# A change to a kernel

A Trainium2 kernel in raw Bass. Each change is traced through the code before it is run; then its result is given, and at the end why.

## The inputs

From the reference program:

~~~python
D_MODEL = 1024
BATCH = 1
SEQ = 512
DEPTH = 2
DEC_BATCH = 8
DEC_SEQ = 4
PAST_LEN = 256
PAGE_SIZE = 128
N_A = DEPTH // 2
N_B = DEPTH - N_A
RWKV_HEAD = 64
RWKV_H = D_MODEL // RWKV_HEAD
LORA_DECAY = 64
LORA_A = 64
LORA_V = 32
LORA_G = 160
GN_EPS = 64e-5
N_HEADS = 16
HEAD_DIM = 64
N_KV = 4
GROUP = N_HEADS // N_KV
CMP_STRIDE = 16
CMP_LEN = 2 * CMP_STRIDE
CMP_HID = 2 * HEAD_DIM
SEL_BLOCK = 64
N_SEL = 16
WINDOW = 512
Q_BLOCK = 64
QROW_BUDGET = 256
D_FF = 2816
RMS_EPS = 1e-6
NEG_INF = -1e30
FORCED_SCORE = 1e4
kernel_name = 'yoco_rwkv7_nsa_macaron_step'
RWKV_PARAMS = ('rw_mu', 'rw_w_rkv', 'rw_w0', 'rw_w1', 'rw_w2', 'rw_a0', 'rw_a1', 'rw_a2',
               'rw_g1', 'rw_g2', 'rw_k_k', 'rw_k_a', 'rw_r_k', 'rw_lnx_w', 'rw_lnx_b', 'rw_w_o')
~~~

The reference program's inputs, by name, type and shape:

~~~text
x_prompt: float32 [1, 512, 1024]
x_sample: float32 [8, 4, 1024]
cache_cs: float32 [20, 128, 4, 4, 64]
cache_win: float32 [8, 256, 2, 4, 64]
state_shift: float32 [1, 8, 1024]
state_wkv: float32 [1, 8, 16, 64, 64]
page_table: int32 [8, 2]
norm_g: float32 [2, 3, 1024]
ffn_w_in: float32 [2, 2, 1024, 5632]
ffn_w_out: float32 [2, 2, 2816, 1024]
rw_mu: float32 [1, 6, 1024]
rw_w_rkv: float32 [1, 3, 1024, 1024]
rw_w0: float32 [1, 1024]
rw_w1: float32 [1, 1024, 64]
rw_w2: float32 [1, 64, 1024]
rw_a0: float32 [1, 1024]
rw_a1: float32 [1, 1024, 64]
rw_a2: float32 [1, 64, 1024]
rw_g1: float32 [1, 1024, 160]
rw_g2: float32 [1, 160, 1024]
rw_k_k: float32 [1, 1024]
rw_k_a: float32 [1, 1024]
rw_r_k: float32 [1, 16, 64]
rw_lnx_w: float32 [1, 1024]
rw_lnx_b: float32 [1, 1024]
rw_w_o: float32 [1, 1024, 1024]
rw_v0: float32 [0, 1024]
rw_v1: float32 [0, 1024, 32]
rw_v2: float32 [0, 32, 1024]
kv_norm_g: float32 [1024]
kv_w: float32 [1024, 1536]
cmp_pos: float32 [2, 32, 64]
cmp_w1: float32 [2, 2048, 128]
cmp_w2: float32 [2, 128, 64]
b_w_in: float32 [1, 1024, 1072]
b_w_o: float32 [1, 1024, 1024]
final_g: float32 [1024]
~~~

## The kernel

This version passes the check below. Parts that the changes do not touch are left out, as marked.

~~~python
import math
from contextlib import ExitStack
import numpy as np
import concourse.bass as bass
from concourse import mybir
F32 = mybir.dt.float32
F32R = mybir.dt.float32r
I32 = mybir.dt.int32
ALU = mybir.AluOpType
ACT = mybir.ActivationFunctionType
AX = mybir.AxisListType.X
P = 128
D = 1024
DT = D // P
SEQ, DEC_B, DEC_T = 512, 8, 4
TOK = SEQ + DEC_B * DEC_T
HALF = TOK // 2
DFF = 2816
FT = DFF // P
FT_IN = (6, 6, 6, 4)
# ... lines 21 to 30 left out
SLOT = DT * TOK
RAW = 2 * D
EV = DT + 1
# ... lines 34 to 36 left out
WH = 6 * SLOT
WL = WH + 2 * RAW
FFN_END = WL + 2 * RAW
XR = 3 * SLOT
QTR = 4 * P
# ... lines 42 to 56 left out
ARENA = 10 * SLOT
# ... lines 58 to 73 left out
STAGES, IN_SLOTS, _k, _ks, _n = {}, {}, 0, 0, 0
def _stages(*stages):
    global _k, _ks, _n
    for name, pairs, split in stages:
        STAGES[name] = (_k, pairs, _ks if split else None)
        IN_SLOTS[name] = _n
# ... lines 80 to 93 left out
def end_of(name):
    return STAGES[name][0] + STAGES[name][1]
# ... lines 96 to 138 left out
    own = t // DEC_T == s // DEC_T
# ... lines 140 to 178 left out
        self.engine, self.sem, self.n = engine, sem, 0
    def do(self, instruction):
        instruction.then_inc(self.sem, 1)
        self.n += 1
        return self.n
    def wait(self, n=None):
        self.engine.wait_ge(self.sem, self.n if n is None else n)
def program(nc, I, O):
    with ExitStack() as ctx:
        def sb(name, shape, dt=F32):
            return ctx.enter_context(nc.sbuf_tensor(name, shape, dt))
        def sem(name):
            return ctx.enter_context(nc.semaphore(name))
        base = -(-nc.sbuf_base // 32) * 32
        arena = sb("arena", [P, ARENA])
        raw = sb("raw", [P, 2, RAW])
# ... lines 195 to 203 left out
        ring_h, ring_l = split_at("ring_h", WH, 7 * QTR), split_at("ring_l", WL, 7 * QTR)
        wh, wl = split_at("wh", WH, 2, RAW), split_at("wl", WL, 2, RAW)
        const = sb("const", [P, C_ALL])
        sg = sb("sg", [P, 2, TOK])
# ... lines 208 to 210 left out
        rr = sb("rr", [P, TOK])
# ... lines 212 to 216 left out
        pst = ctx.enter_context(nc.psum_tensor("banks", [P, 8, 512], F32))
        def ar(off, *shape, p0=0, p1=P):
# ... lines 219 to 226 left out
            elif len(shape) == 4:
                v = v.rearrange("p (a b c d) -> p a b c d", a=shape[0], b=shape[1], c=shape[2])
            return v
# ... lines 230 to 243 stand in the diff
            if f % 2:
                return 2 * j + part
            return [(x, p) for n in range(5) for x, p in ((n, 0), (n - 1, 1)) if 0 <= x < 4].index((j, part))
        def stage_waits(engine, f, j):
            if j >= len(XSTG[f]):
                engine.wait_ge(xop_split, 8 * f + order_of(f, j - len(XSTG[f]), 1) + 1)
# ... lines 250 to 256 left out
        def halves(ap):
            return ap.rearrange("p (h c) -> p h c", h=2)
# ... lines 259 to 311 left out
        landed = [sem("slot0_landed"), sem("slot1_landed")]
        multiplied = [sem("slot0_multiplied"), sem("slot1_multiplied")]
        taken = [sem("set0_taken"), sem("set1_taken")]
        w_hi = [sem("slot0_high"), sem("slot1_high")]
        w_split = [sem("slot0_split"), sem("slot1_split")]
        gate_done = [sem("gate0_done"), sem("gate1_done")]
# ... lines 318 to 324 stand in the diff
        acc_step, xh_done, xn_split, rr_ready = sem("acc_step"), sem("xh_done"), sem("xn_split"), sem("rr_ready")
        gate_scaled = [sem("gate0_scaled"), sem("gate1_scaled")]
# ... lines 327 to 371 left out
        def _(sp):
            def stream(name, src):
                k0, n, _ = STAGES[name]
                with sp.Fori(0, n) as i:
                    for s in range(2):
                        sp.wait_ge(multiplied[s], i + k0)
                        sp.dma_start(raw[:, s, :], src[bass.ds(2 * i + s, 1)].rearrange("o p c -> p (o c)"))\
                            .then_inc(landed[s], 16)
# ... lines 380 to 409 stand in the diff
                for c in "ABCD":
                    a = tiles_before(f"in{c}{f}")
                    stream_split(f"in{c}{f}", I["w_in"][f, a:a + FT_IN["ABCD".index(c)]],
                                 after=after if c == "A" else None)
                    stream_split(f"out{c}{f}", I["w_out"][f], a * P)
            for part in range(4):
                sp.dma_start(hT[:, 2 * part:2 * part + 2], I["x"][:, 2 * part:2 * part + 2])\
                    .then_inc(x_in[part], 16)
# ... lines 418 to 436 left out
        def _(pe):
# ... lines 438 to 441 left out
            def take_split(s, k, ks):
                pe.wait_ge(w_split[s], ks + 1)
                pe.wait_ge(taken[s], k)
            def norm(n, bank=0):
                if n == 0:
                    pe.wait_ge(const_in, 16)
                pe.wait_ge(acc_step, EV * (n + 1))
                for half in range(2):
                    last = mm(pst[:, bank + half, 0:HALF], ones, acc[:, half * HALF:(half + 1) * HALF],
                              start=True, stop=True)
                last.then_inc(sum_done, 1)
# ... lines 453 to 469 left out
            def split_stage(name, ah, al, ready=None, n=None):
                k0, pairs, ks = STAGES[name]
# ... lines 472 to 483 left out
            def eighth(bank, quarter, f, b, js, start, stop):
                for j in js:
                    w = slice((4 * quarter + j) * P, (4 * quarter + j + 1) * P)
                    xh_j, xl_j = xop_h[f][j][:, b, :], xop_l[f][j][:, b, :]
                    for wt, x, first, last in ((ring_h, xh_j, start and j == 0, False), (ring_h, xl_j, False, False),
# ... lines 489 to 534 stand in the diff
            def out_stage(name):
                k0, pairs, ks = STAGES[name]
                f, tiles, hidden = int(name[-1]), FT_IN["ABCD".index(name[3])], hidden_before(name)
                def tile(s, ft):
                    return times(4 * s, s, ft, hh[f][:, ft, :], hl[f][:, ft, :], ft == 0, ft == tiles - 1)
                for x in range(2):
                    pe.wait_ge(hid_done[x], hidden + tiles // 2 - 1)
# ... lines 542 to 1053 left out
        def _(act):
            def split(name, i, s):
                k0, _, ks = STAGES[name]
                cols = cols_of(name)
                act.wait_ge(landed[s], (i + k0) * 16 + 16)
                act.wait_ge(multiplied[s], i + k0)
                act.activation(wh[:, s, 0:cols], raw[:, s, 0:cols], ACT.Copy).then_inc(w_hi[s], 1)
            def pipeline(name, finish, following=None, after=None, begun=False, unroll=False):
                pairs = STAGES[name][1]
                def pair(i, begun=False):
                    if not begun:
                        split(name, i, 1)
                    finish(i, 0)
                    split(name, i + 1, 0)
                    finish(i, 1)
                if begun:
                    pair(0, True)
                if unroll:
                    for i in range(1 if begun else 0, pairs - 1):
                        pair(i)
                else:
                    with act.Fori(1 if begun else 0, pairs - 1) as i:
                        pair(i)
                split(name, pairs - 1, 1)
                finish(pairs - 1, 0)
                if following:
                    following()
# ... lines 1081 to 1102 stand in the diff
                act.activation(wh[:, s, 0:cols_of(name)], raw[:, s, 0:cols_of(name)], ACT.Copy).then_inc(w_hi[s], 1)
            def high(q, t, dst):
                act.activation(dst[:, t, :], hT[:, t, :], ACT.Copy, scale=par(q, t)).then_inc(xh_done, 1)
            def operands(f, q, j):
                stage_waits(act, f, j)
                x = staged(f, j)
                for t, out in ((2 * j, x[:, 0:8:7, :]), (2 * j + 1, x[:, 1:3, :])):
                    act.activation(out, halves(hT[:, t, :]), ACT.Copy, scale=par(q, t)).then_inc(xg_done, 1)
                act.wait_ge(xg_done, 8 * f + 2 * j + 2)
                act.activation(xop_h[f][j][:, 0:3, :], x[:, 0:3, :], ACT.Copy).then_inc(xop_hi, 1)
            def operand_sums(f, j):
                act.wait_ge(xt_done, 4 * f + j + 1)
                act.activation(xop_h[f][j][:, 3:7, :], staged(f, j)[:, 3:7, :], ACT.Copy).then_inc(xop_hi, 1)
# ... lines 1116 to 1127 left out
            def operands_of(name, n, f, q):
                k0 = STAGES[name][0]
                def finish(i, s):
                    j = 2 * i + s
                    act.wait_ge(taken[s], i + k0 + 1)
# ... lines 1133 to 1135 left out
                    operand_sums(f, j)
                return finish
            def norm(n, bank=0):
# ... lines 1139 to 1144 stand in the diff
                def tail(t):
                    s = t % 2
                    act.wait_ge(hid_ready[s], hidden + t // 2 + 1)
# ... lines 1148 to 1181 stand in the diff
                for x, c in enumerate("ABCD"):
                    out, k = f"out{c}{f}", end_of(f"out{c}{f}")
                    in_stage(f"in{c}{f}", out, before if c == "A" else None)
                    if c == "D":
# ... lines 1186 to 1194 stand in the diff
                act.wait_ge(filled[b], seen[b])
# ... lines 1196 to 1201 left out
            for j in range(4):
# ... lines 1203 to 1213 stand in the diff
            ffn(0, 1, before=0)
            norm(1)
            for n, (fn, out) in enumerate(((ACT.Tanh, sg[0:64, 0, :]), (ACT.Copy, sg[0:64, 1, :]),
# ... lines 1217 to 1221 left out
                act.activation(halves(out), pst[0:m, 2 * n:2 * n + 2, 0:HALF], fn).then_inc(lora_act, 1)
# ... lines 1223 to 1230 left out
            k0, pairs, _ = STAGES["v"]
# ... lines 1232 to 1308 left out
            act.activation(halves(gn_rows), empty(0)[32:48, :, 0:HALF], ACT.Sqrt, bias=eps[32:48, 1:2],
                           scale=1.0 / HD).then_inc(emptied[0], 1)
            act.wait_ge(wkv_out, 32)
# ... lines 1312 to 1320 stand in the diff
            for n in range(2 * pairs):
                s = n % 2
                act.wait_ge(multiplied[s], k0 + n // 2 + 1)
                for m in range(2):
                    ins = act.activation(halves(kvT[:, 2 * n + m, :]), bank2(4 * s + 2 * m), ACT.Copy)
                ins.then_inc(taken[s], 1)
# ... lines 1327 to 1355 left out
            for n in range(10):
# ... lines 1357 to 1361 left out
                    dst, m = v_new[:, n - 8, :], 32
# ... lines 1363 to 1375 stand in the diff
                if n == 1:
                    norm(4, 4)
# ... lines 1378 to 1435 left out
            split("bo", 0, 0)
            act.wait_ge(o_taken, DT + 4)
# ... lines 1438 to 1445 stand in the diff
        def _(dve):
            own = Steps(dve, dve_step)
            do = own.do
            def split(name, i, s):
                ks = STAGES[name][2]
                cols = cols_of(name)
                dve.wait_ge(w_hi[s], i + ks + 1)
                dve.tensor_tensor(wl[:, s, 0:cols], raw[:, s, 0:cols], wh[:, s, 0:cols].bitcast(F32), ALU.subtract)\
                   .then_inc(w_split[s], 1)
            def pipeline(name, finish, following=None, after=None, begun=False, unroll=False):
                pairs = STAGES[name][1]
                def pair(i, begun=False):
                    if not begun:
                        split(name, i, 1)
                    finish(i, 0)
                    split(name, i + 1, 0)
                    finish(i, 1)
                if begun:
                    pair(0, True)
                if unroll:
                    for i in range(1 if begun else 0, pairs - 1):
                        pair(i)
                else:
                    with dve.Fori(1 if begun else 0, pairs - 1) as i:
                        pair(i)
                split(name, pairs - 1, 1)
                finish(pairs - 1, 0)
                if following:
                    following()
# ... lines 1475 to 1492 stand in the diff
                dve.tensor_tensor(xop_l[f][j][:, c, :], staged(f, j)[:, c, :],
                                  xop_h[f][j][:, c, :].bitcast(F32), ALU.subtract).then_inc(xop_split, 1)
            def clear(n):
                if n:
                    dve.wait_ge(sum_done, n)
                dve.memset(acc[:], 0.0).then_inc(acc_step, 1)
# ... lines 1499 to 1511 left out
            def norm(n, q, last=False):
                inverse_root(n)
                for ft in range(DT):
                    ins = dve.scalar_tensor_tensor(out=xn[:, ft, :], in0=hT[:, ft, :], scalar=par(q, ft),
                                                   in1=rr[:], op0=ALU.mult, op1=ALU.mult)
                    if last:
                        ins.then_inc(y_done, 1)
                if not last:
                    ins.then_inc(xn_done, 1)
            def in_stage(name, out, before=None):
                f, slots = int(name[-1]), 2 * STAGES[name][1]
                k0, hidden = STAGES[name][0], hidden_before(name)
                def tail(t):
                    s = t % 2
                    dve.wait_ge(hid_hi[s], hidden + t // 2 + 1)
                    dve.tensor_tensor(hl[f][:, t, :], sg[:, s, :], hh[f][:, t, :].bitcast(F32), ALU.subtract)\
# ... lines 1528 to 1564 stand in the diff
                    out, rooted = f"out{c}{f}", 16 * f + 4 * x
                    in_stage(f"in{c}{f}", out, before if c == "A" else None)
                    if c == "D":
                        clear(n)
                        pipeline(out, add(out, 1, 0.5, n, scaled, rooted=rooted), following, begun=True,
# ... lines 1570 to 1577 stand in the diff
                    dve.wait_ge(multiplied[s], i + (k0 + 1))
# ... lines 1579 to 1616 left out
            do(dve.tensor_scalar(const[:, C_PAR + 21 * 8:C_PAR + 22 * 8],
                                 const[:, C_PAR + Q_KA * 8:C_PAR + Q_KA * 8 + 8], -1.0, 1.0, ALU.mult, ALU.add))
# ... lines 1619 to 1630 stand in the diff
            ffn(0, 1, before=lambda: inverse_root(0))
# ... lines 1632 to 1815 left out
            for ft in range(DT):
# ... lines 1817 to 1819 left out
                dve.tensor_tensor(halves(t_r[:, ft, :]), halves(t_r[:, ft, :]), buf, ALU.mult)\
                   .then_inc(emptied[b], 1)
            clear(2)
# ... lines 1823 to 1832 stand in the diff
            ffn(1, 3, before=second_root)
            norm(3, Q_KVN)
# ... lines 1835 to 1845 left out
            dve.wait_ge(vt_ev, 10)
# ... lines 1847 to 1860 stand in the diff
                s = n % 2
                if n + 1 < 2 * pairs:
# ... lines 1863 to 1866 left out
                dve.wait_ge(multiplied[s], k0 + n // 2 + 1)
# ... lines 1868 to 1987 left out
            for ft in range(DT):
                dve.wait_ge(oh_done, ft + 1)
# ... lines 1990 to 1997 stand in the diff
        def _(pool):
            own = Steps(pool, pool_step)
            def operand_sums(f, j):
                x = staged(f, j)
                b11, b21, b22, t1, t2, t3, t4, b12 = (x[:, n, :] for n in range(8))
                pool.wait_ge(xg_done, 8 * f + 2 * j + 1)
                pool.tensor_tensor(t1, b12, b11, ALU.subtract).then_inc(t_step, 1)
                pool.wait_ge(xg_done, 8 * f + 2 * j + 2)
                pool.wait_ge(t_step, 8 * f + 2 * j + 1)
                pool.tensor_tensor(t2, b22, t1, ALU.subtract).then_inc(t_step, 1)
                pool.tensor_tensor(t3, b22, b12, ALU.subtract)
                pool.wait_ge(t_step, 8 * f + 2 * j + 2)
                pool.tensor_tensor(t4, b21, t2, ALU.subtract).then_inc(xt_done, 1)
            def weight_sums(name):
# ... lines 2012 to 2031 stand in the diff
                operand_sums(0, j)
            weight_sums("inA0")
# ... lines 2034 to 2039 left out
                .then_inc(win_out, 16)
# ... lines 2041 to 2047 stand in the diff
            pool.wait_ge(shifts_done, 1)
# ... lines 2049 to 2067 left out
            for ft in range(DT):
# ... lines 2069 to 2073 left out
                                             UU[0:32, o:o + 64].unsqueeze(1).to_broadcast([32, DEC_B, HD]), seq,
                                             ALU.mult)
                ins.then_inc(um_u_ready, 1)
            pool.wait_ge(wkv_ready, DT)
            pool.dma_start(O["s_wkv"], s0T).then_inc(wkv_out, 16)
            for j in range(4):
# ... lines 2080 to 2086 stand in the diff
            pool.wait_ge(multiplied[0], k)
            pool.wait_ge(multiplied[1], k)
# ... lines 2089 to 2112 left out
            pool.wait_ge(taken[1], k)
# ... lines 2114 to 2119 left out
            pool.wait_ge(vt_ev, 10)
            for b in range(DEC_B):
                pool.dma_start(O["s_winv"][b, PAST - DEC_T:PAST, :], v_new[DEC_T * b:DEC_T * b + DEC_T, 1, :])\
                    .then_inc(win_out, 16)
            for j in range(4):
# ... lines 2125 to 2131 stand in the diff
            pool.wait_ge(multiplied[1], k)
            pool.dma_start(wgt, I["w_gate"]).then_inc(gate_w_in, 16)
            pool.wait_ge(rr_ready, 5)
            pool.memset(sg[:].rearrange("p a b -> p (a b)")[:, 0:1024], 0.0).then_inc(qbd_zero, 1)
# ... lines 2136 to 2146 left out
            for S in range(PAIRS):
# ... lines 2148 to 2162 left out
                        .then_inc(caches_in, 16)
                if S == DEC_B * NPG:
                    sample_gates()
            pool.dma_start(vwin_c, I["win_v"].rearrange("b (g p) c -> p (b g) c", g=NPG)).then_inc(vwin_in, 16)
            for j in range(4):
                operand_sums(3, j)
            for c in "ABCD":
                weight_sums(f"in{c}3")
def tiles_of(w, group):
    k, n = w.shape[-2:]
    lead = w.shape[:-2]
# ... lines 2174 to 2232 left out
    for name, shape in _OUTS.items():
# ... lines 2234 to 2249 left out
~~~

## The check

Each version is built for the chip and then run in the instruction-level simulator with its race detector on. The run must end, and the outputs must be finite and agree with the reference within bounds. A version can fail by a data race, a semaphore race, a deadlock, NaN or inf, wrong values, a read of memory that it has not written, or a refusal by the build. The simulator fills memory that was never written with NaN and refuses most reads of bytes that still belong to an earlier tile.

## Change 1, to the kernel above

~~~diff
--- before.py
+++ after.py
@@ -230,14 +230,17 @@
         hT, xn = ar(H0, DT, TOK), ar(XN, DT, TOK)
         sums_w = ar(SUMS, 4 * QTR)
         up = [ar(WH + 7 * QTR, HALF), ar(WL + 7 * QTR, HALF)]
+        up_both = arena[:, WH + 7 * QTR:WH + 7 * QTR + 4 * RAW].rearrange("p (h c) -> p h c", h=2)[:, :, 0:HALF]
         def raw_part(s, g, half):
             return raw[:, s, :].rearrange("p (g j h c) -> p g h j c", g=2, h=2, c=P)[:, g, half]
         def quarters(ap):
-            n = ap.shape[1] // QTR
-            return ap.rearrange("p (j c) -> p j c", c=P) if n == 1 else ap.rearrange("p (h j c) -> p h j c", h=n, c=P)
-        RAW_PARTS = ((slice(0, 2 * QTR),
-                      lambda s: raw[:, s, 0:D].rearrange("p (j h c) -> p h j c", h=2, c=P)),
-                     (slice(2 * QTR, 3 * QTR), lambda s: raw_part(s, 1, 1)))
+            return ap.rearrange("p (j c) -> p j c", c=P)
+        def weight_part(s, e):
+            return {0: lambda: raw_part(s, 0, 0), 3: lambda: raw_part(s, 0, 1), 5: lambda: raw_part(s, 1, 1)}.get(
+                e, lambda: quarters(sums_w[:, QTR * SUM_AT[e]:QTR * (SUM_AT[e] + 1)]))()
+        SUM_AT = {1: 0, 2: 1, 4: 2, 6: 3}
+        def ring_part(ring, e):
+            return quarters(ring[:, QTR * e:QTR * (e + 1)])
         def staged(f, j):
             return ar(XSTG[f][j % len(XSTG[f])], 8, HALF)
         def order_of(f, j, part):
@@ -318,7 +321,8 @@
         hid_hi = [sem("hidden0_high"), sem("hidden1_high")]
         hid_done = [sem("hidden0_done"), sem("hidden1_done")]
         eighth_done, snap, up_done = sem("eighth_done"), sem("snap"), sem("up_done")
-        sums, sums_hi, sums_split = sem("sums"), sem("sums_high"), sem("sums_split")
+        pool_sums, dve_sums, part_hi, part_split = (
+            sem("pool_sums"), sem("dve_sums"), sem("part_high"), sem("part_split"))
         hid_ready = [sem("hidden0_ready"), sem("hidden1_ready")]
         xg_done, xt_done, xop_hi, xop_split = sem("xg_done"), sem("xt_done"), sem("xop_high"), sem("xop_split")
         t_step = sem("t_step")
@@ -380,30 +384,19 @@
             def stream_split(name, src, c0=0, after=None, free=None):
                 k0, n, ks = STAGES[name]
                 cols = cols_of(name)
-                slots, is_in = IN_SLOTS[name], name.startswith("in")
-                alone = after or free or is_in
                 def one(i, s):
                     sp.wait_ge(w_split[s], i + ks)
-                    if is_in and slots + 2 * i:
-                        sp.wait_ge(sums, 4 * i + 2 * (slots + s) - 2)
-                    elif not is_in:
-                        sp.wait_ge(sums, 2 * (slots + s) - 2)
                     sp.dma_start(raw[:, s, 0:cols],
                                  src[bass.ds(2 * i + s, 1)].rearrange("o p c -> p (o c)")[:, c0:c0 + cols])\
                         .then_inc(landed[s], 16)
-                if alone:
+                if after or free:
                     for s in range(2):
                         if after:
                             sp.wait_ge(multiplied[s], end_of(after))
-                        elif free and s == 1:
+                        elif s == 1:
                             free()
                         one(0, s)
-                if is_in:
-                    for i in range(1, n):
-                        for s in range(2):
-                            one(i, s)
-                    return
-                with sp.Fori(1 if alone else 0, n) as i:
+                with sp.Fori(1 if after or free else 0, n) as i:
                     for s in range(2):
                         one(i, s)
             def stream_ffn(f, after=None):
@@ -489,46 +482,68 @@
                                                (ring_l, xh_j, False, stop and j == 3)):
                         ins = mm(pst[:, bank, 0:HALF], wt[:, w], x, start=first, stop=last, skip_group_check=True)
                 return ins
-            def in_slot(name, i, s, fresh=False, n=None):
+            def in_slot(name, i, s, fresh=False, n=None, opens=False):
                 f = int(name[-1])
                 k0, _, ks = STAGES[name]
                 slot = IN_SLOTS[name] + s
-                x_bank, y_bank, w_bank, z_bank = range(4 * s, 4 * s + 4)
-                take_split(s, i + k0, i + ks)
+                x_bank, w_bank, y_bank, z_bank = range(4 * s, 4 * s + 4)
+                def part(e):
+                    pe.wait_ge(part_split, i * 12 + (6 * slot + min(e, 5) + 1))
+                def snapped(x):
+                    pe.wait_ge(snap, i * 8 + (4 * slot + x))
+                pe.wait_ge(taken[s], i + k0)
                 if s == 1 and n is not None:
                     pe.wait_ge(root_done, n + 1)
+                part(0)
+                if opens:
+                    pe.wait_ge(xop_split, 8 * f + 1)
+                    for bank in (y_bank, z_bank):
+                        eighth(bank, 0, f, 0, [0], True, True)
                 if fresh:
                     for j in range(3):
                         pe.wait_ge(xop_split, 8 * f + order_of(f, j, 0) + 1)
-                        eighth(y_bank, 1, f, 1, [j], True, True)
                         eighth(x_bank, 0, f, 0, [j], True, True)
+                    part(1)
+                    for j in range(3):
                         pe.wait_ge(xop_split, 8 * f + order_of(f, j, 1) + 1)
-                        eighth(w_bank, 2, f, 6, [j], True, True)
+                        eighth(w_bank, 1, f, 5, [j], True, True)
                     pe.wait_ge(xop_split, 8 * f + order_of(f, 3, 0) + 1)
-                    eighth(y_bank, 1, f, 1, [3], True, True)
                     eighth(x_bank, 0, f, 0, [3], True, True).then_inc(eighth_done, 1)
-                    pe.wait_ge(xop_split, 8 * f + 8)
-                    eighth(w_bank, 2, f, 6, [3], True, True).then_inc(eighth_done, 1)
+                    part(3)
+                    snapped(1)
+                    eighth(y_bank, 3, f, 1, range(4), False, True)
+                    pe.wait_ge(xop_split, 8 * f + order_of(f, 3, 1) + 1)
+                    eighth(w_bank, 1, f, 5, [3], True, True).then_inc(eighth_done, 1)
+                    part(2)
+                    eighth(x_bank, 2, f, 4, range(4), False, True).then_inc(eighth_done, 1)
+                    if n is not None:
+                        norm(n, 4)
+                    snapped(3)
+                    part(4)
+                    eighth(x_bank, 4, f, 3, [0], False, True).then_inc(eighth_done, 1)
+                    eighth(x_bank, 4, f, 3, [1, 2, 3], False, True).then_inc(eighth_done, 1)
                 else:
-                    eighth(y_bank, 1, f, 1, range(4), True, True)
                     eighth(x_bank, 0, f, 0, range(4), True, True).then_inc(eighth_done, 1)
-                    eighth(w_bank, 2, f, 6, range(4), True, True).then_inc(eighth_done, 1)
-                pe.wait_ge(sums_split, i * 4 + (2 * slot + 1))
-                pe.wait_ge(snap, i * 8 + (4 * slot + 1))
-                eighth(x_bank, 3, f, 4, range(4), False, True).then_inc(eighth_done, 1)
-                if s == 0 and n is not None:
-                    norm(n, 4)
-                eighth(z_bank, 4, f, 3, range(4), True, True).then_inc(eighth_done, 1)
-                pe.wait_ge(snap, i * 8 + (4 * slot + 2))
-                eighth(x_bank, 5, f, 5, range(4), False, True).then_inc(eighth_done, 1)
-                pe.wait_ge(sums_split, i * 4 + (2 * slot + 2))
-                pe.wait_ge(snap, i * 8 + (4 * slot + 3))
+                    part(1)
+                    eighth(w_bank, 1, f, 5, range(4), True, True).then_inc(eighth_done, 1)
+                    part(2)
+                    snapped(1)
+                    eighth(x_bank, 2, f, 4, range(4), False, True).then_inc(eighth_done, 1)
+                    part(3)
+                    eighth(y_bank, 3, f, 1, range(4), False, True).then_inc(eighth_done, 1)
+                    part(4)
+                    snapped(3)
+                    eighth(x_bank, 4, f, 3, range(4), False, True).then_inc(eighth_done, 1)
+                pe.wait_ge(w_split[s], i + (ks + 1))
+                eighth(w_bank, 5, f, 6, range(4), False, True).then_inc(eighth_done, 1)
+                part(6)
+                snapped(4)
                 eighth(z_bank, 6, f, 2, range(4), False, True).then_inc(multiplied[s], 1)
             def in_stage(name, fresh=False, n=None):
                 pairs = STAGES[name][1]
                 if fresh:
                     for s in range(2):
-                        in_slot(name, 0, s, s == 0, n)
+                        in_slot(name, 0, s, s == 0, n, True)
                 with pe.Fori(1 if fresh else 0, pairs) as i:
                     for s in range(2):
                         in_slot(name, i, s)
@@ -1081,22 +1096,17 @@
                 finish(pairs - 1, 1)
                 if after:
                     after()
-            def weights_a(name, t, used=None):
-                k0, s = STAGES[name][0], t % 2
-                act.wait_ge(landed[s], (k0 + t // 2) * 16 + 16)
+            def weights(name, t, e, used=None):
+                k0, n, s = STAGES[name][0], IN_SLOTS[name] + t, t % 2
+                if e in (0, 3, 5):
+                    act.wait_ge(landed[s], (k0 + t // 2) * 16 + 16)
+                elif e in (1, 4):
+                    act.wait_ge(pool_sums, 2 * n + (1 if e == 1 else 2))
+                else:
+                    act.wait_ge(dve_sums, 2 * n + (1 if e == 2 else 2))
                 if used:
                     used()
-                for c, part in RAW_PARTS:
-                    ins = act.activation(quarters(ring_h[:, c]), part(s), ACT.Copy)
-                ins.then_inc(w_hi[s], 1)
-            def weights_s(name, t, used=lambda g: None):
-                n = IN_SLOTS[name] + t
-                act.wait_ge(sums, 2 * n + 1)
-                used(1)
-                act.activation(ring_h[:, 3 * QTR:6 * QTR], sums_w[:, 0:3 * QTR], ACT.Copy).then_inc(sums_hi, 1)
-                act.wait_ge(sums, 2 * n + 2)
-                used(2)
-                act.activation(ring_h[:, 6 * QTR:7 * QTR], sums_w[:, 3 * QTR:4 * QTR], ACT.Copy).then_inc(sums_hi, 1)
+                act.activation(ring_part(ring_h, e), weight_part(s, e), ACT.Copy).then_inc(part_hi, 1)
             def out_weights(name, s):
                 k0 = STAGES[name][0]
                 act.wait_ge(landed[s], k0 * 16 + 16)
@@ -1139,6 +1149,13 @@
                 act.wait_ge(sum_done, n + 1)
                 act.activation(halves(rr[:]), bank2(bank), ACT.Sqrt, bias=eps[:, 0:1], scale=1.0 / D)\
                    .then_inc(root_done, 1)
+            def first_weights(name, k=None):
+                def some(es, s):
+                    def go():
+                        for e in es:
+                            weights(name, 0, e, (lambda: act.wait_ge(multiplied[s], k)) if k is not None else None)
+                    return go
+                return some(range(4), 0), some(range(4, 7), 1)
             def in_stage(name, out, n=None):
                 f, slots = int(name[-1]), 2 * STAGES[name][1]
                 k0, hidden = STAGES[name][0], hidden_before(name)
@@ -1148,34 +1165,42 @@
                     act.activation(hh[f][:, t, :], sg[:, s, :], ACT.Copy).then_inc(hid_hi[s], 1)
                 for t in range(slots):
                     s, k = t % 2, IN_SLOTS[name] + t
-                    x, z = pst[:, 4 * s, 0:HALF], pst[:, 4 * s + 3, 0:HALF]
+                    x, w, y, z = (pst[:, 4 * s + n, 0:HALF] for n in range(4))
+                    def following(e):
+                        if t + 1 < slots:
+                            weights(name, t + 1, e)
+                        elif e == 1:
+                            out_weights(out, 0)
+                        elif e == 5:
+                            out_weights(out, 1)
+                    act.wait_ge(eighth_done, 6 * k + 1)
+                    act.activation(y, x, ACT.Copy).then_inc(snap, 1)
+                    following(0)
+                    if t == 0 and n is not None:
+                        act.wait_ge(acc_step, EV * (n + 1))
                     if hidden + t // 2:
                         act.wait_ge(hid_done[s], hidden + t // 2)
+                    act.wait_ge(eighth_done, 6 * k + 2)
+                    act.activation(sg[:, s, 0:HALF], w, ACT.Copy).then_inc(snap, 1)
+                    following(1)
+                    act.wait_ge(eighth_done, 6 * k + 3)
+                    act.wait_ge(snap, 4 * k + 2)
+                    act.activation(w, x, ACT.Copy).then_inc(snap, 1)
                     if t == 0 and n is not None:
-                        act.wait_ge(acc_step, EV * (n + 1))
-                    act.wait_ge(eighth_done, 5 * k + 1)
-                    act.activation(sg[:, s, 0:HALF], x, ACT.Copy).then_inc(snap, 1)
+                        norm(n, 4)
                     if t:
                         tail(t - 1)
-                    act.wait_ge(eighth_done, 5 * k + 2)
-                    if t + 1 < slots:
-                        weights_a(name, t + 1)
-                    else:
-                        out_weights(out, 0)
-                    act.wait_ge(eighth_done, 5 * k + 3)
-                    act.activation(sg[:, s, HALF:TOK], x, ACT.Copy).then_inc(snap, 1)
-                    if t == 0 and n is not None:
-                        norm(n, 4)
-                    act.wait_ge(eighth_done, 5 * k + 4)
-                    act.activation(up[1], z, ACT.Copy).then_inc(snap, 1)
-                    act.wait_ge(eighth_done, 5 * k + 5)
-                    act.activation(up[0], x, ACT.Copy).then_inc(snap, 1)
-                    if t + 1 < slots:
-                        weights_s(name, t + 1, lambda g, k=k, s=s, m=k0 + t // 2 + 1:
-                                  act.wait_ge(eighth_done, 5 * k + 5) if g == 1 else act.wait_ge(multiplied[s], m))
-                    else:
-                        out_weights(out, 1)
-                    act.wait_ge(gate_scaled[s], hidden + t // 2 + 1)
+                    following(2)
+                    act.wait_ge(eighth_done, 6 * k + 4)
+                    following(3)
+                    act.wait_ge(eighth_done, 6 * k + 5)
+                    act.activation(z, x, ACT.Copy).then_inc(snap, 1)
+                    following(4)
+                    act.wait_ge(eighth_done, 6 * k + 6)
+                    following(5)
+                    act.wait_ge(multiplied[s], k0 + t // 2 + 1)
+                    following(6)
+                    act.wait_ge(taken[s], k0 + t // 2 + 1)
                     act.activation(sg[:, s, :], sg[:, s, :], ACT.Silu).then_inc(gate_done[s], 1)
                 tail(slots - 1)
             def ffn(f, n, following=None, before=None, scaled=None):
@@ -1186,9 +1211,7 @@
                         pipeline(out, squares(out, n, scaled), following, begun=True, unroll=scaled is not None)
                     else:
                         nxt = f"in{'ABCD'[x + 1]}{f}"
-                        pipeline(out, lambda i, s: None,
-                                 lambda: weights_a(nxt, 0, lambda: act.wait_ge(multiplied[0], k)),
-                                 lambda: weights_s(nxt, 0, lambda g: act.wait_ge(multiplied[1], k)), begun=True)
+                        pipeline(out, lambda i, s: None, *first_weights(nxt, k), begun=True)
             seen = [0, 0, 0, 0]
             def empty(b):
                 seen[b] += 1
@@ -1203,11 +1226,12 @@
                 act.wait_ge(x_in[j], 16)
                 operands(0, Q_G00, j)
                 if j == 1:
-                    weights_a("inA0", 0)
+                    weights("inA0", 0, 0)
                 if j:
                     operand_sums(0, j - 1)
             operand_sums(0, 3)
-            weights_s("inA0", 0)
+            for e in range(1, 7):
+                weights("inA0", 0, e)
             for ft in range(DT):
                 square(0, ft, ft % 2)
             act.wait_ge(const_in, 16)
@@ -1312,9 +1336,9 @@
             finish = operands_of("wo", 2, 1, Q_G02)
             for n in range(4):
                 if n == 3:
-                    weights_a("inA1", 0)
+                    first_weights("inA1")[0]()
                 finish(n // 2, n % 2)
-            weights_s("inA1", 0)
+            first_weights("inA1")[1]()
             ffn(1, 3, before=2)
             norm(3)
             k0, pairs, _ = STAGES["kv"]
@@ -1363,13 +1387,14 @@
                 act.activation(dst, pst[0:m, b, 0:256], ACT.Copy).then_inc(vt_ev, 1)
             act.wait_ge(kv_out, 16)
             act.wait_ge(keys_kept, 1)
-            weights_a("inA2", 0)
             for j in range(4):
                 operands(2, Q_G10, j)
+                weights("inA2", 0, j)
                 if j:
                     operand_sums(2, j - 1)
-            weights_s("inA2", 0)
             operand_sums(2, 3)
+            for e in range(4, 7):
+                weights("inA2", 0, e)
             ffn(2, 4, lambda: split("q", 0, 0), scaled=(Q_G11, xh))
             for n in range(1, 2 * STAGES["q"][1]):
                 split("q", n // 2, n % 2)
@@ -1438,8 +1463,7 @@
             for ft in range(DT):
                 act.activation(xh[:, ft, :], oT[:, ft, :], ACT.Copy).then_inc(oh_done, 1)
             pipeline("bo", operands_of("bo", 5, 3, Q_G12),
-                     lambda: weights_a("inA3", 0, lambda: act.wait_ge(multiplied[0], end_of("bo"))),
-                     lambda: weights_s("inA3", 0, lambda g: act.wait_ge(multiplied[1], end_of("bo"))), unroll=True)
+                     *first_weights("inA3", end_of("bo")), unroll=True)
             ffn(3, 6, before=5)
             norm(6)
         @block.vector
@@ -1475,18 +1499,31 @@
                 finish(pairs - 1, 1)
                 if after:
                     after()
-            def weights_a(name, t):
-                ks, s = STAGES[name][2], t % 2
-                dve.wait_ge(w_hi[s], ks + t // 2 + 1)
-                for c, part in RAW_PARTS:
-                    ins = dve.tensor_tensor(quarters(ring_l[:, c]), part(s), quarters(ring_h[:, c].bitcast(F32)),
-                                            ALU.subtract)
-                ins.then_inc(w_split[s], 1)
-            def weights_s(name, t, part):
-                n, c = IN_SLOTS[name] + t, (slice(3 * QTR, 6 * QTR), slice(6 * QTR, 7 * QTR))[part]
-                dve.wait_ge(sums_hi, 2 * n + part + 1)
-                dve.tensor_tensor(ring_l[:, c], sums_w[:, c.start - 3 * QTR:c.stop - 3 * QTR],
-                                  ring_h[:, c].bitcast(F32), ALU.subtract).then_inc(sums_split, 1)
+            def weights(name, t, e):
+                k0, ks, n, s = STAGES[name][0], STAGES[name][2], IN_SLOTS[name] + t, t % 2
+                s3, s2, s1, s4 = (quarters(sums_w[:, QTR * x:QTR * (x + 1)]) for x in range(4))
+                if e == 1:
+                    dve.wait_ge(landed[s], (k0 + t // 2) * 16 + 16)
+                    dve.wait_ge(pool_sums, 2 * n + 1)
+                    if n:
+                        dve.wait_ge(part_split, 6 * n - 3)
+                    dve.tensor_tensor(s2, raw_part(s, 1, 1), s3, ALU.subtract).then_inc(dve_sums, 1)
+                if e == 3:
+                    dve.wait_ge(dve_sums, 2 * n + 1)
+                    if n:
+                        dve.wait_ge(part_split, 6 * n)
+                    dve.tensor_tensor(s4, raw_part(s, 0, 1), s2, ALU.subtract).then_inc(dve_sums, 1)
+                dve.wait_ge(part_hi, 7 * n + e + 1)
+                ins = dve.tensor_tensor(ring_part(ring_l, e), weight_part(s, e), ring_part(ring_h, e).bitcast(F32),
+                                        ALU.subtract)
+                ins.then_inc(w_split[s] if e == 5 else part_split, 1)
+            def first_weights(name):
+                def some(es):
+                    def go():
+                        for e in es:
+                            weights(name, 0, e)
+                    return go
+                return some(range(4)), some(range(4, 7))
             def low_operands(f, j, part):
                 c = (slice(0, 3), slice(3, 7))[part]
                 dve.wait_ge(xop_hi, 8 * f + order_of(f, j, part) + 1)
@@ -1528,37 +1565,34 @@
                        .then_inc(hid_done[s], 1)
                 for t in range(slots):
                     s, k, h = t % 2, IN_SLOTS[name] + t, hidden + t // 2 + 1
-                    x, y, w, z = (pst[:, 4 * s + n, 0:HALF] for n in range(4))
-                    g0, g1 = sg[:, s, 0:HALF], sg[:, s, HALF:TOK]
-                    dve.wait_ge(snap, 4 * k + 1)
-                    do(dve.tensor_tensor(g0, y, g0, ALU.add))
+                    x, w = (pst[:, 4 * s + n, 0:HALF] for n in range(2))
+                    def following(e):
+                        if t + 1 < slots:
+                            weights(name, t + 1, e)
+                        elif e == 1:
+                            split(out, 0, 0)
+                        elif e == 5:
+                            split(out, 0, 1)
+                    following(0)
+                    following(1)
                     if t:
                         tail(t - 1)
-                    if t + 1 < slots:
-                        weights_a(name, t + 1)
-                    else:
-                        split(out, 0, 0)
                     if t == 0 and before:
                         before()
+                    following(2)
+                    following(3)
                     dve.wait_ge(snap, 4 * k + 4)
-                    dve.tensor_tensor(up[1], x, up[1], ALU.add).then_inc(up_done, 1)
-                    dve.tensor_tensor(up[0], w, up[0], ALU.add).then_inc(up_done, 1)
+                    dve.tensor_tensor(up[1], x, sg[:, s, 0:HALF], ALU.add).then_inc(up_done, 1)
+                    following(4)
+                    dve.wait_ge(eighth_done, 6 * k + 6)
+                    dve.tensor_tensor(up[0], w, sg[:, s, 0:HALF], ALU.add).then_inc(up_done, 1)
+                    following(5)
                     dve.wait_ge(multiplied[s], k0 + t // 2 + 1)
-                    dve.tensor_tensor(g1, z, g1, ALU.add).then_inc(taken[s], 1)
-                    own.wait()
-                    dve.wait_ge(taken[s], k0 + t // 2 + 1)
-                    dve.tensor_tensor(sg[:, s, :], sg[:, s, :], rr[:], ALU.mult).then_inc(gate_scaled[s], 1)
-                    if t + 1 < slots:
-                        weights_s(name, t + 1, 0)
-                    else:
-                        split(out, 0, 1)
+                    dve.wait_ge(up_done, 2 * k + 2)
+                    dve.tensor_tensor(halves(sg[:, s, :]), pst[:, 4 * s + 2:4 * s + 4, 0:HALF], halves(rr[:]), ALU.mult)                       .then_inc(taken[s], 1)
+                    following(6)
                     dve.wait_ge(gate_done[s], h)
-                    dve.wait_ge(up_done, 2 * k + 2)
-                    dve.tensor_tensor(sg[:, s, 0:HALF], sg[:, s, 0:HALF], up[0], ALU.mult)
-                    dve.tensor_tensor(sg[:, s, HALF:TOK], sg[:, s, HALF:TOK], up[1], ALU.mult)\
-                       .then_inc(hid_ready[s], 1)
-                    if t + 1 < slots:
-                        weights_s(name, t + 1, 1)
+                    dve.tensor_tensor(halves(sg[:, s, :]), halves(sg[:, s, :]), up_both, ALU.mult)                       .then_inc(hid_ready[s], 1)
                 tail(slots - 1)
             def ffn(f, n, following=None, before=None, scaled=None):
                 for x, c in enumerate("ABCD"):
@@ -1570,8 +1604,7 @@
                                  unroll=scaled is not None)
                     else:
                         nxt = f"in{'ABCD'[x + 1]}{f}"
-                        pipeline(out, add(out, 1, 0.5, rooted=rooted), lambda: weights_a(nxt, 0),
-                                 lambda: [weights_s(nxt, 0, p) for p in range(2)], begun=True)
+                        pipeline(out, add(out, 1, 0.5, rooted=rooted), *first_weights(nxt), begun=True)
             def add(name, tiles, factor, n=None, scaled=None, rooted=None, operands=None):
                 k0 = STAGES[name][0]
                 def finish(i, s):
@@ -1619,12 +1652,12 @@
             for j in range(4):
                 low_operands(0, j, 0)
                 if j == 1:
-                    weights_a("inA0", 0)
+                    weights("inA0", 0, 0)
                 if j:
                     low_operands(0, j - 1, 1)
             low_operands(0, 3, 1)
-            for part in range(2):
-                weights_s("inA0", 0, part)
+            for e in range(1, 7):
+                weights("inA0", 0, e)
             for ft in range(DT):
                 sum_square(0, ft, ft % 2)
             dve.wait_ge(const_in, 16)
@@ -1823,10 +1856,9 @@
             finish = add("wo", 2, 1.0, 2, operands=1)
             for n in range(4):
                 if n == 3:
-                    weights_a("inA1", 0)
+                    first_weights("inA1")[0]()
                 finish(n // 2, n % 2)
-            for part in range(2):
-                weights_s("inA1", 0, part)
+            first_weights("inA1")[1]()
             def second_root():
                 inverse_root(2)
                 dve.wait_ge(wkv_out, 32)
@@ -1847,14 +1879,14 @@
             dve.wait_ge(kv_out, 16)
             dve.tensor_copy(ar(KEYS, 4, TOK), kvT[:, 0:4, :]).then_inc(keys_kept, 1)
             dve.wait_ge(keys_kept, 1)
-            weights_a("inA2", 0)
             for j in range(4):
                 low_operands(2, j, 0)
+                weights("inA2", 0, j)
                 if j:
                     low_operands(2, j - 1, 1)
-            for part in range(2):
-                weights_s("inA2", 0, part)
             low_operands(2, 3, 1)
+            for e in range(4, 7):
+                weights("inA2", 0, e)
             ffn(2, 4, lambda: split("q", 0, 0), scaled=(0, Q_G11, xh, xl))
             k0, pairs, _ = STAGES["q"]
             for n in range(2 * pairs):
@@ -1990,8 +2022,7 @@
                 dve.tensor_tensor(xl[:, ft, :], oT[:, ft, :], xh[:, ft, :].bitcast(F32), ALU.subtract)\
                    .then_inc(o_split, 1)
             clear(5)
-            pipeline("bo", add("bo", 2, 1.0, 5, operands=3), lambda: weights_a("inA3", 0),
-                     lambda: [weights_s("inA3", 0, p) for p in range(2)], unroll=True)
+            pipeline("bo", add("bo", 2, 1.0, 5, operands=3), *first_weights("inA3"), unroll=True)
             ffn(3, 6, before=lambda: inverse_root(5))
             norm(6, Q_FIN, last=True)
         @block.gpsimd
@@ -2012,20 +2043,14 @@
                 k0, pairs, _ = STAGES[name]
                 for t in range(2 * pairs):
                     n, s = IN_SLOTS[name] + t, t % 2
-                    a11, a12, a21, a22 = (raw_part(s, g, half) for g in range(2) for half in range(2))
-                    s2, s1, s3, s4 = (quarters(sums_w[:, QTR * x:QTR * (x + 1)]) for x in range(4))
+                    s3, s1 = (quarters(sums_w[:, QTR * x:QTR * (x + 1)]) for x in (0, 2))
                     pool.wait_ge(landed[s], 16 * (k0 + t // 2 + 1))
                     if n:
-                        pool.wait_ge(sums_split, 2 * n - 1)
-                    do(pool.tensor_tensor(s1, a21, a22, ALU.add))
-                    pool.tensor_tensor(s3, a11, a21, ALU.subtract)
-                    own.wait()
-                    pool.tensor_tensor(s2, s1, a11, ALU.subtract).then_inc(sums, 1)
+                        pool.wait_ge(part_split, 6 * n - 4)
+                    pool.tensor_tensor(s3, raw_part(s, 0, 0), raw_part(s, 1, 0), ALU.subtract).then_inc(pool_sums, 1)
                     if n:
-                        pool.wait_ge(sums_split, 2 * n)
-                    pool.wait_ge(sums, 2 * n + 1)
-                    pool.tensor_tensor(s4, a12, s2, ALU.subtract).then_inc(sums, 1)
-            do = own.do
+                        pool.wait_ge(part_split, 6 * n - 1)
+                    pool.tensor_tensor(s1, raw_part(s, 1, 0), raw_part(s, 1, 1), ALU.add).then_inc(pool_sums, 1)
             pool.dma_start(const[:, C_PAR:C_PAR + 21 * 8], I["params"]).then_inc(params_in, 16)
             pool.dma_start(const[:, 0:C_PAR], I["const"]).then_inc(const_in, 16)
             for j in range(4):
@@ -2041,7 +2066,7 @@
             pool.dma_start(O["s_winv"][:, 0:PAST - DEC_T, :], I["win_v"][:, DEC_T:PAST, :]).then_inc(win_out, 16)
             for c in "BCD":
                 weight_sums(f"in{c}0")
-            pool.wait_ge(sums_split, 2 * FT)
+            pool.wait_ge(part_split, 6 * FT)
             pool.dma_start(w_g2a, I["g2"][0:P]).then_inc(lora_in, 16)
             pool.dma_start(w_g2b, I["g2"][P:160]).then_inc(lora_in, 16)
             pool.dma_start(expand, I["expand"]).then_inc(expand_in, 16)
@@ -2080,7 +2105,7 @@
                 operand_sums(1, j)
             for c in "ABCD":
                 weight_sums(f"in{c}1")
-            pool.wait_ge(sums_split, 4 * FT)
+            pool.wait_ge(part_split, 12 * FT)
             pool.wait_ge(shift_out, 16)
             pool.dma_start(cw1, I["cw1"]).then_inc(cw_in, 16)
             k = end_of("outD1")
@@ -2125,7 +2150,7 @@
                 operand_sums(2, j)
             for c in "ABCD":
                 weight_sums(f"in{c}2")
-            pool.wait_ge(sums_split, 6 * FT)
+            pool.wait_ge(part_split, 18 * FT)
             pool.dma_start(att, I["att"]).then_inc(att_in, 16)
             k = end_of("outD2")
             pool.wait_ge(multiplied[0], k)
~~~

### Trace

1. Hunks in order.
- Views: adds `up_both`, `weight_part`, `SUM_AT`, `ring_part`, and drops `RAW_PARTS`.
- Semaphores: `pool_sums`, `dve_sums`, `part_hi`, `part_split` replace `sums`, `sums_hi`, `sums_split`. `w_hi` and `w_split` stay.
- SP: `stream_split` loses the `sums` waits and the unrolled in-stage loop.
- PE: `in_slot` takes seven parts, banks in order x, w, y, z, with six `eighth_done` per slot.
- ACT: `weights` replaces `weights_a`/`weights_s`. `first_weights` is added, the snapshots of x now go into PSUM banks, and the callers are rewritten.
- DVE: the same renaming, with s2 and s4 now made here. `following(e)` covers the next slot or `split(out, 0, s)`. The gate and up arithmetic is fused.
- Pool: `weight_sums` makes only s3 and s1. Later waits use `part_split` at 6·FT, 12·FT and 18·FT.

2. Is the algebra still a product? The parts are a11, s3=a11-a21, s2=a22-s3, a12, s1=a21+a22, a22, s4=a12-s2. The operands they meet are b11, t3, t2, b21, t1, t4, b22. Bank x holds P1, then P1+P6, then +P5. Bank y is a copy of P1 plus a12·b21, which is c11. Bank w first holds P7, saved to `sg`, and is then overwritten with P1+P6 and gains a22·(b21-t2). Bank z is the copy of x plus s4·b22, which is c12. Adding saved P7 to x and w gives c22 and c21. All four blocks come out right.

3. Does `up_both` name the two halves of `up`? WH = 6·4352 = 26112 and 7·QTR = 3584. The range starts at 29696 and its halves are 2·RAW = 4096 apart, so the second starts at WL+7·QTR. It ends at 37888, below ARENA = 43520. The view is sound.

4. Would PE accumulate onto bytes that ACT wrote? The Trainium skill's PSUM page says ACT writes leave the written-bits alone, and a matmul without the first flag adds only where a bit is set. `for bank in (y_bank, z_bank): eighth(bank, 0, f, 0, [0], True, True)` sets them over 0:HALF before `activation(y, x)` runs. For slot 1, `norm(n, 4)` uses banks 4 and 5, and the opening of banks 6 and 7 comes after the `root_done` wait. inA is covered on both slots.

5. PE against ACT and DVE in one bank. `activation(y, x)` follows `eighth_done` 6k+1. Outside the fresh slot, PE next writes w, then x only after `snapped(1)`. `activation(w, x)` follows 6k+3, and PE next touches x and w only after `snapped(3)`. `activation(z, x)` follows 6k+5 while PE writes w. DVE reads x after snap 4k+4, w after 6k+6, and y and z after `multiplied`. The fresh slot also makes six increments: P1, P7, P6, the two pieces of P5, and the a22 product. No conflict appears.

6. Counts of `part_split`. Parts 0, 1, 2, 3, 4 and 6 make one each, so slot n ends at 6n+6, and `6 * slot + min(e, 5) + 1` gives 1..5 and 6. Pool overwrites s3 after 6n-4, which is part 1 of slot n-1, and s1 after 6n-1, which is part 4. DVE overwrites s2 after 6n-3 and s4 after 6n. For n=1 these are 2, 5, 3, 6, all correct.

7. Can SP overwrite `raw[s]` too soon with the `sums` waits gone? It waits `w_split[s]`, raised by DVE at e=5. DVE reaches that after `part_hi` 7n+6, so ACT has read parts 0, 3 and 5. ACT's e=4 waited `pool_sums` 2n+2, so Pool has finished too. DVE's own s2 and s4 reads are earlier on its strict FIFO. The buffer is guarded.

8. Ring reuse by the out weights. wh slot 0 covers columns 0..767, ring parts 0 and 1, and is written after 6k+2. wh slot 1 covers 2048..2815, parts 4 and 5, written after 6k+6. Both are free by then.

9. Who now raises `w_hi` for an in stage? The removed ACT code ended `ins.then_inc(w_hi[s], 1)` once per slot, and the removed DVE code waited `w_hi[s], ks + t // 2 + 1`, so in slots were counted. The new ACT line ends `.then_inc(part_hi, 1)` for every e. DVE chooses `w_split[s] if e == 5 else part_split` and never touches `w_hi`. The remaining printed increments are in ACT `split` and `out_weights` only.

10. Who still waits on it? DVE `split`, unchanged, has `dve.wait_ge(w_hi[s], i + ks + 1)`. The lines that advance `_ks` are left out, but the same ks serves `w_split`. PE waits `w_split[s], i + (ks + 1)`, and in slots do raise that semaphore, so ks counts the in pairs. inA0 has six tiles, three pairs, and ks = 0, so outA0 has ks = 3.

11. Follow inA0 into outA0. At t=5, DVE `following(1)` calls `split(out, 0, 0)` and needs `w_hi[0]` >= 4. ACT's `following(1)` runs `out_weights(out, 0)`, which lifts `w_hi[0]` from 0 to 1. ACT goes on and then stops in the t=5 body: `tail(4)` needs `hid_ready[0]` at 3. DVE issues that for t=4 before t=5 begins, so ACT passes it. ACT then waits `eighth_done`, up to 6k+6, and `multiplied`, which PE can meet. After that it waits `taken[1]` >= 3, which DVE raises only after its stuck split.

12. Could a later ACT step fill the count? ACT's next slot-0 increment is `split(out, 1, 0)`. That needs `multiplied[0]` past the first out pair, and so `w_split[0]` = 4, which only the blocked DVE instruction makes. SP also withholds that load until `w_split[0]` >= 4. The circle is closed on every schedule. Later callers (`first_weights`, the other in stages) share the missing increment but are never reached.

13. Weighing. Banks, ring parts, sums and raw reuse hold as far as the run gets. The lost `w_hi` increment is certain and is met at the end of the first in stage, before any output is complete. The forecast is a hang, with DVE on `w_hi[0]` >= 4 while it stands at 1.

Verdict before the run: it deadlocks (chance of passing: 3 in 100).

### Result

The version deadlocked.

~~~text
DeadlockException: Deadlock detected!
simulate(): machine quiescent with 12 timeline(s) still parked — deadlock:
  Core 0: DVE waits for ACT, ACT waits for DVE.
  The program has branches, so an instruction said to be still to come may never run.
  Core 0: DVE is stuck at I-20965 (TensorTensor, kernel.py:1477): slot0_high (Sem106) is 1 and must be >= 4. ACT I-16273 (Activation, kernel.py:1075) would add 1, but comes 3 instructions after I-16268, where ACT is stuck; 51 more instructions would add to it.
  Core 0: ACT is stuck at I-16268 (Activation, kernel.py:1204): set1_taken (Sem105) is 2 and must be >= 3. DVE I-20976 (TensorTensor, kernel.py:1592) would add 1, but comes 6 instructions after I-20965, where DVE is stuck; 105 more instructions would add to it.
  Core 0: SP is stuck at I-27741 (FusedRegOps, just before kernel.py:389): slo
~~~

## Trying a fix

Steps 9 to 12 found this: slot0_high is 1, DVE needs 4; the three inA0 slots added none, and ACT waits set1_taken. Behind it, inA1, inA2 and inA3 hide a second circle: part 1 awaits `pool_sums`, while Pool's `operand_sums` awaits later `xg_done`. SP's line is cut.

~~~diff
--- before.py
+++ after.py
@@ -1107,5 +1107,6 @@
                 if used:
                     used()
-                act.activation(ring_part(ring_h, e), weight_part(s, e), ACT.Copy).then_inc(part_hi, 1)
+                act.activation(ring_part(ring_h, e), weight_part(s, e), ACT.Copy)\
+                   .then_inc(w_hi[s] if e == 5 else part_hi, 1)
             def out_weights(name, s):
                 k0 = STAGES[name][0]
@@ -1156,5 +1157,5 @@
                             weights(name, 0, e, (lambda: act.wait_ge(multiplied[s], k)) if k is not None else None)
                     return go
-                return some(range(4), 0), some(range(4, 7), 1)
+                return some(range(1), 0), some(range(1, 7), 1)
             def in_stage(name, out, n=None):
                 f, slots = int(name[-1]), 2 * STAGES[name][1]
@@ -1390,9 +1391,10 @@
             for j in range(4):
                 operands(2, Q_G10, j)
-                weights("inA2", 0, j)
+                if j == 0:
+                    weights("inA2", 0, 0)
                 if j:
                     operand_sums(2, j - 1)
             operand_sums(2, 3)
-            for e in range(4, 7):
+            for e in range(1, 7):
                 weights("inA2", 0, e)
             ffn(2, 4, lambda: split("q", 0, 0), scaled=(Q_G11, xh))
@@ -1514,5 +1516,8 @@
                         dve.wait_ge(part_split, 6 * n)
                     dve.tensor_tensor(s4, raw_part(s, 0, 1), s2, ALU.subtract).then_inc(dve_sums, 1)
-                dve.wait_ge(part_hi, 7 * n + e + 1)
+                if e == 5:
+                    dve.wait_ge(w_hi[s], ks + t // 2 + 1)
+                else:
+                    dve.wait_ge(part_hi, 6 * n + min(e, 5) + 1)
                 ins = dve.tensor_tensor(ring_part(ring_l, e), weight_part(s, e), ring_part(ring_h, e).bitcast(F32),
                                         ALU.subtract)
@@ -1524,5 +1529,5 @@
                             weights(name, 0, e)
                     return go
-                return some(range(4)), some(range(4, 7))
+                return some(range(1)), some(range(1, 7))
             def low_operands(f, j, part):
                 c = (slice(0, 3), slice(3, 7))[part]
@@ -1882,9 +1887,10 @@
             for j in range(4):
                 low_operands(2, j, 0)
-                weights("inA2", 0, j)
+                if j == 0:
+                    weights("inA2", 0, 0)
                 if j:
                     low_operands(2, j - 1, 1)
             low_operands(2, 3, 1)
-            for e in range(4, 7):
+            for e in range(1, 7):
                 weights("inA2", 0, e)
             ffn(2, 4, lambda: split("q", 0, 0), scaled=(0, Q_G11, xh, xl))
~~~

Part 5 now raises `w_hi`, so outA0 finds three counts plus its own. The other six parts count `part_hi` to 6n+6. Only part 0 precedes the last operands, so Pool can reach its weight sums before ACT needs them; the later parts still follow `multiplied`. The new risk is in left-out lines: the operand order inside `operands_of` or `add`, another wait on a changed count, or a memory overlap never yet reached. Chance of passing: 66 in 100.

The patched version passed the check.

The run confirms that both parts of the patch together let the program end correctly; it was not run on a chip. The restored count is a cure. The second circle was never shown by a run and, for inA1 and inA3, rests on left-out lines of `operands_of`. "the later parts still follow `multiplied`" is false for inA0, whose calls of `weights` pass no `used`; for `first_weights("inA1")`, which passes no k, and for inA2, whose calls pass no `used` either, it holds only through other waits. Before stages B to D the patch also moves parts 1 to 3 behind the last `finish`, which this circle does not require, since no operands are made there.

## Why change 1 failed

The rule comes from the code and the message: a wait whose remaining increments lie behind itself never ends. Before the change, `weights_a` raised `w_hi[s]` once per in slot, so the pair count ks was right for both `w_hi` and `w_split`. A chip would hang likewise, since the Trainium skill's page on debugging hangs lists unsatisfiable semaphore waits as a cause (not run).

The second rule, read from the code alone, is that engines that wait on each other must issue in compatible order. For inA2, ACT met part 1 and its wait on `pool_sums` before `operands(2, Q_G10, 2)`, while Pool runs all four `operand_sums(2, j)` before `weight_sums("inA2")`. Formerly `weights_a` waited for no sums from Pool, and `weights_s`, which waited for Pool's sums, came after the operands of inA1, inA2 and inA3.

The trace in hindsight. The forecast was right. Steps 9 to 12 decided it and hold. Step 10 inferred ks = 3 with the `_ks` lines left out; the message's threshold agrees.

The trace missed the later circles. In inA2 the printed lines show one. In inA1, ACT runs `first_weights("inA1")[0]()` ahead of `finish` for n == 3, and part 1 needs `pool_sums`. Pool first runs `operand_sums(1, 3)`, which needs an `xg_done` that likely comes from that finish; inA3 has the same shape. The patched version has none of them, since ACT and DVE take only part 0 before the last operands. The patched version passed with the bank order of steps 4 and 5 left as it was.

To carry over. When increments move to a new semaphore, list every remaining wait on the old one and recount its threshold, including in helpers shared with other stages. When an engine's work is split finer, recheck that each producer's issue order matches the consumer's.
